# A change to a kernel

A Trainium2 kernel in Tile. Each change is traced through the code before it is run; then its result is given, and at the end why.

## The inputs

From the reference program:

~~~python
D_MODEL = 1024
BATCH = 1
SEQ = 256
DEPTH = 4
N_MIXERS = 3
HEAD_DIM = 64
PLE_DIM = 256
D_FF = 4 * D_MODEL
NORM_EPS = 1e-6
NEG_INF = -1e30
Q_BLOCK = 128
REL_BUCKETS = 32
REL_MAX_DIST = 128
REL_HEADS = D_MODEL // HEAD_DIM
DA_HEADS = D_MODEL // (2 * HEAD_DIM)
DA_IN = 3 * D_MODEL
NSA_HEADS = D_MODEL // HEAD_DIM
NSA_KV_GROUPS = 4
NSA_GROUP_SIZE = NSA_HEADS // NSA_KV_GROUPS
NSA_CMP_LEN = 32
NSA_CMP_STRIDE = 16
NSA_CMP_HIDDEN = 256
NSA_SEL_LEN = 64
NSA_TOP_N = 16
NSA_WINDOW = 512
NSA_Q_CHUNK = 64
NSA_FORCE_SCORE = 1e4
NSA_KV_DIM = NSA_KV_GROUPS * HEAD_DIM
NSA_IN = NSA_HEADS * HEAD_DIM + 6 * NSA_KV_DIM + 3 * NSA_HEADS
FOX_HEADS = D_MODEL // HEAD_DIM
FOX_IN = 3 * D_MODEL + FOX_HEADS
N_DA = (DEPTH + 2) // 3
N_NSA = (DEPTH + 1) // 3
N_FOX = DEPTH // 3
DEPTH_2 = 2
A_WIDTH = D_MODEL // 2
A_HEADS = A_WIDTH // HEAD_DIM
DILATED_BRANCHES = ((128, 1), (512, 4), (2048, 16))
BLOCK = 128
B_WIDTH = D_MODEL // 2
B_GROUPS = 4
CHUNK = 128
CONV_WIDTH = 31
def setup_inputs(seed=0):
    out = dict(first_inputs(seed))
    for name, value in second_inputs(seed + 1).items():
        if name != "x":
            out[name + "_2"] = value
    return out
def setup_inputs(seed=0):
    import zlib
    import numpy as np
    out = dict(_drawn_inputs(seed))
    spreads = {}
    factors = {'da_subln': 2.967,
     'rel_bias_2': 8.0,
     'norm1_g_2': 4.989,
     'norm2_g_2': 4.582,
     'b_ada_2': 5.853,
     'ev_gmlp_ln_g_2': 8.0,
     'ev_gmlp_ln_b_2': 8.0,
     'ev_b_s_2': 8.0,
     'od_b_dw_2': 30.737,
     'od_conv_ln_g_2': 8.0,
     'od_conv_ln_b_2': 39.389,
     'moe_b_group_2': 8.0,
     'moe_b_router_2': 8.0}
    for name, (base, spread) in spreads.items():
        noise = np.random.default_rng([zlib.crc32(name.encode()), seed]).standard_normal(out[name].shape)
        drawn = base * np.exp(spread * noise) if base else spread * noise
        out[name] = __import__('jax').numpy.asarray(drawn.astype(out[name].dtype))
    for name, factor in factors.items():
        out[name] = (out[name] * factor).astype(out[name].dtype)
    return out
~~~

## The kernel

This version passes the check below. Parts that the changes do not touch are left out, as marked.

~~~python
import math
from contextlib import ExitStack, contextmanager
from itertools import cycle, repeat
import numpy as np
import concourse.bass as bass
import concourse.tile as tile
from concourse import mybir
from concourse._compat import with_exitstack
F32 = mybir.dt.float32
F32R = mybir.dt.float32r
BF16 = mybir.dt.bfloat16
I32 = mybir.dt.int32
# ... lines 13 to 32 left out
class Net:
# ... lines 34 to 91 left out
    def pipeline(self, items, stages, us):
        state = [None] * len(items)
        for t in range(len(items) + len(stages) - 1):
            todo = [(t - k, f) for k, f in enumerate(stages) if f is not None and 0 <= t - k < len(items)]
            for i, f in todo:
                state[i] = f(items[i], state[i])
                self.fill(us / len(todo))
# ... lines 99 to 376 left out
        return self.toeplitz("T1", 4 * c)
    def toeplitz(self, name, h0):
        t = self.tm([128, 4, 256])
        M = self.tables[name, h0 // 4]
        self.nc.sync.dma_start(t, bass.AP(tensor=M.tensor, offset=M.offset + 127,
                                          ap=[[384, 128], [128 * 385, 4], [1, 256]]))
        return t
    def proj_a(self, xT, w, c0, scale=1.0, perm=False, ntile=4, outs=None):
        u = w if outs else self.unit(w, c0, perm=perm)
        res = []
        for b in range(0, ntile, 2):
            p = self.pB([128, 2, S])
            for j in range(2):
                yield from self.mm_a(p[:, j], xT, u, b + j)
            t = outs[b // 2] if outs else self.one([128, 2, S], "qk", bufs=self.bq)
            self.nc.scalar.mul(t, p, scale)
            res.append(t)
        return res
    def proj_2(self, xT, w, c0, scale=1.0):
        u = [self.piece(w[:, c0:c0 + 256])]
        p = self.pB([128, 2, S])
        for j in range(2):
            yield from self.mm_a(p[:, j], xT, u, j)
        t = self.one([128, 2, S], "qk", bufs=self.bq)
        self.nc.scalar.mul(t, p, scale)
        return t
    def out_proj(self, oT, get, h, parts=(0, 1), y=None):
        first = y is None
        y = y or self.wide()
        for i, k in enumerate(parts):
            for u in range(2):
                yield from self.mm_b(y[u], oT, [get(k, u)], h, start=first and i == 0, stop=not first or i == 1)
        return y
    def values(self, xT, w, c0, n=D, later=False, early=None):
        uv = [early or self.begin_unit(w, c0)] + [self.unit(w, c0 + c) for c in range(512, n, 512)]
        V = [self.one([128, n], "val", bufs=2) for _ in range(2)]
        def part(h, u):
            p = self.pB([128, 512])
            yield from self.mm_b(p, xT, uv[u], h)
            self.nc.scalar.copy(V[h][:, HALVES[u]], p)
        for u in range(len(uv)):
            self.now(part(0, u))
        yield
        for u in range(len(uv) - later):
            self.now(part(1, u))
        return (V, part(1, len(uv) - 1)) if later else V
    def diff_attention(self, xT, oT, half, ia, lam_init):
        nc, v, a = self.nc, self.nc.vector, self.a
        w = a["da_w_in"][ia]
        V, rest = yield from self.values(xT, w, 2048, later=True)
        lq = self.a2([128, 4, 64])
        self.bcast(a["da_lambda"][ia].rearrange("a b -> (a b)"), 256, lq.rearrange("p a b -> p (a b)"))
        e = self.small([128, 2], "lame")
        for c in range(2):
            jk = self.a2([128, 64])
            v.scalar_tensor_tensor(jk, lq[:, 2 * c], 1.0, lq[:, 2 * c + 1], op0=OP.mult, op1=OP.mult,
                                   accum_out=e[:, c:c + 1])
        nc.scalar.activation(e, e, AF.Exp)
        nlam = self.one([128, 1], "nlam")
        v.tensor_sub(nlam, e[:, 1:2], e[:, 0:1])
        v.tensor_scalar(nlam, nlam, -lam_init, None, op0=OP.add)
        sg = self.one([128, 128], "subln")
        self.bcast(a["da_subln"][ia], 128, sg)
        v.tensor_scalar(sg, sg, 1.0 - lam_init, None, op0=OP.mult)
        q, k, T, O, sums = {}, {}, {}, {}, {}
        def load(c):
            if c < 4 and c not in q:
                q[c] = self.spawn(self.proj_2(xT, w, c * 256, -0.125))
                k[c] = self.spawn(self.proj_2(xT, w, 1024 + c * 256))
                if ia:
                    T[c] = self.toeplitz("T1", 4 * c)
                else:
                    T[c] = self.spawn(self.chunk(c))
        rows = lambda c: slice(c * 64, c * 64 + 64)
        def numerators(item, _):
            b, h, grp, then = item
            c = 2 * b + grp[0] // 2
            q_, k_ = self.finish(q[c]), self.finish(k[c])
            if isinstance(T[c], Task):
                T[c] = self.finish(T[c])
            load(c + 1)
            if c == h == 0 and grp[0] == 0:
                self.fill(1.5)
            if c == 3 and h == 0:
                half(-2)
            res = self.scores(
                h, grp,
                lambda i, e: q_[rows(e), i % 2, h * 128:(h + 1) * 128],
                lambda i, e: k_[rows(e), i % 2],
                lambda i, e: T[c][:, 2 * (i % 2) + e, (1 - h) * 128:])
            for t in (q[then], k[then]):
                self.finish(t)
            return res
        def transposed(item, state):
            b, h, grp, _ = item
            s, l = state
            n, nk = len(grp), h + 1
            if grp[0] == 0:
                sums[b, h] = self.small([128, 4], "rl0")
            rl, f = self.small([128, n, 2], "drl"), self.small([128, n], "df")
            v.reciprocal(rl, l)
            self.tick(1)
            v.scalar_tensor_tensor(f, rl[:, :, 1], nlam, l[:, :, 0], op0=OP.mult, op1=OP.mult)
            v.tensor_copy(sums[b, h][:, grp[0]:grp[0] + n], rl[:, :, 0])
            self.tick(1)
            for i in range(n):
                v.scalar_tensor_tensor(s[:, i, 0], s[:, i, 1], f[:, i:i + 1], s[:, i, 0], op0=OP.mult, op1=OP.add)
            pt = self.pB([128, n * nk, 128])
            for i in range(n):
                for kt in range(nk):
                    nc.tensor.transpose(pt[:, i * nk + kt], s[:, i, 0, kt * 128:(kt + 1) * 128], self.ident)
            self.clock += 0.22
            aT = self.one([128, 2, 128], "aT", bufs=3)
            nc.scalar.copy(aT, pt)
            return aT
        def weighed(item, aT):
            b, h, grp, _ = item
            if b:
                self.finish(rest)
            if grp[0] == 0:
                O[b, h] = self.pB([128, 4, 128])
            o = O[b, h]
            nk = h + 1
            for i, hd in enumerate(grp):
                cs = slice((4 * b + hd) * 128, (4 * b + hd + 1) * 128)
                for kt in range(nk):
                    nc.tensor.matmul(o[:, hd], aT[:, i * nk + kt], V[kt][:, cs], start=kt == 0, stop=kt == nk - 1)
            self.clock += 0.43
            if grp[-1] != 3:
                return None
            ss = self.small([128, 4], "dss")
            for hd in range(4):
                jk = self.one([128, 128], "djk", BF16)
                nc.scalar.activation(jk, o[:, hd], AF.Square, accum_out=ss[:, hd:hd + 1])
            on = self.a2([128, 512])
            return on, self.aside(normed(o, on, ss, sums[b, h]))
        def normed(o, on, ss, rl0):
            v.tensor_tensor(ss, ss, rl0, OP.mult)
            yield
            v.tensor_tensor(ss, ss, rl0, OP.mult)
            yield
            r = yield from self.rsq_steps(ss, 1.0 / 128, 4)
            v.tensor_tensor(r, r, rl0, OP.mult)
            yield
            for hd in range(4):
                self.weighted = v.scalar_tensor_tensor(on[:, hd * 128:(hd + 1) * 128], o[:, hd], r[:, hd:hd + 1], sg,
                                                       op0=OP.mult, op1=OP.mult)
                yield
        def out(item, state):
            b, h, _, _ = item
            if state is not None:
                on, chain = state
                self.settle(chain)
                if b == h == 1:
                    self.fill(4)
                self.transpose_in(on, oT, h, 512, 4 * b)
                if b == 1:
                    half(h)
                elif h:
# ... lines 536 to 542 stand in the diff
        sc = [self.pB([128, n, kn]) for _ in range(2)]
        for j, i in enumerate(grp):
            for e in range(2):
                nc.tensor.matmul(sc[e][:, j], q(i, e), k(i, e)[:, :kn], start=True, stop=True)
        self.clock += 0.86
        s = self.a2([128, n, 2, kn])
        m = self.small([128, n, 2], "am")
        l = self.small([128, n, 2], "al")
        for j, i in enumerate(grp):
            for e in range(2):
                v.tensor_tensor_reduce(s[:, j, e], sc[e][:, j], table(i, e), 1.0, 3e38, OP.add, OP.min,
                                       m[:, j, e:e + 1])
                self.tick()
                nc.scalar.activation(s[:, j, e], s[:, j, e], AF.Exp, bias=m[:, j, e:e + 1], scale=-1.0,
                                     accum_out=l[:, j, e:e + 1])
        return s, l
    def turned(self, h, grp, s):
        nc = self.nc
        nk = h + 1
        pt = self.pB([128, 4, 128])
        for b in range(4):
            j, e, kt = b // (2 * nk), b // nk % 2, b % nk
            nc.tensor.transpose(pt[:, b], s[:, j, e, kt * 128:(kt + 1) * 128], self.ident)
        pT = self.a2([128, 4, 128])
        nc.scalar.copy(pT, pt)
        self.clock += 0.44
        return pT
    def weigh(self, h, grp, pT, v_, o):
        nk = h + 1
        for j, i in enumerate(grp):
            for kt in range(nk):
                for e in range(2):
                    self.nc.tensor.matmul(o(i, e), v_(i, e, kt), pT[:, (2 * j + e) * nk + kt],
                                          start=kt == 0, stop=kt == nk - 1)
        self.clock += 0.44
    def attention(self, blocks, load, v_, oT, half, us, rest=None):
        rows = lambda e: slice(64 * e, 64 * e + 64)
        O, loaded = {}, {0: load(0)}
        rest = rest and self.spawn(rest)
        def numerators(item, _):
            b, h, grp, then = item
            c = 2 * b + grp[0] // 2
            q, k, table = loaded[c]
            q_, k_ = self.finish(q), self.finish(k)
            if c + 1 < 2 * blocks and c + 1 not in loaded:
                loaded[c + 1] = load(c + 1)
            if c == 3 and h == 0:
                half(-2)
            res = self.scores(
                h, grp,
                lambda m, e: q_[rows(e), m % 2, h * 128:(h + 1) * 128],
                lambda m, e: k_[rows(e), m % 2],
                lambda m, e: table(h, m % 2, e))
            for t in loaded[then][:2]:
                self.finish(t)
            return res
        def transposed(item, state):
            s, l = state
            v = self.nc.vector
            v.reciprocal(l, l)
            self.weighted = v.tensor_tensor(s, s, l[:, :, :, None].to_broadcast(s.shape), OP.mult)
            return self.turned(item[1], item[2], s)
        def weighed(item, pT):
            b, h, grp, _ = item
            if b and rest:
                self.finish(rest)
            if grp[0] == 0:
                O[b, h] = self.pB([128, 4, 128])
            self.weigh(h, grp, pT, lambda m, e, kt: v_(b, m, e, kt), lambda m, e: O[b, h][rows(e), m])
            if grp[-1] == 3:
                self.into(oT, h, 4 * b, O[b, h])
                return True
        def out(item, done):
            b, h, _, _ = item
            if done:
                if b == blocks - 1:
                    half(h)
                elif h:
                    half(-1)
        self.pipeline(self.quads(blocks), [numerators, transposed, weighed, out], us)
    @staticmethod
    def quads(blocks):
        items = []
        for b in range(blocks):
            first = [(b, 0, (0, 1)), (b, 1, (0,))]
            if b < blocks - 1:
                items += first + [(b, 1, (1,)), (b, 0, (2, 3))]
            else:
                items += first + [(b, 0, (2, 3)), (b, 1, (1,))]
            items += [(b, 1, (2,)), (b, 1, (3,))]
        of = [2 * b + g[0] // 2 for b, _, g in items]
        return [i + (t,) for i, t in zip(items, of[1:] + of[-1:])]
# ... lines 635 to 702 left out
    def nsa_attention(self, xT, oT, half):
# ... lines 704 to 804 left out
        def numerators(item, _):
            gp, h, br, grp = item
# ... lines 807 to 809 left out
            return self.scores(
                h, grp,
# ... lines 812 to 814 left out
        def transposed(item, state):
            gp, h, br, grp = item
# ... lines 817 to 824 left out
            for j, r in enumerate(grp):
# ... lines 826 to 829 left out
            return self.turned(h, grp, s)
        def weighed(item, pT):
            gp, h, br, grp = item
            if br == 0 and grp[0] == 0:
# ... lines 834 to 843 left out
            for j, r in enumerate(grp):
# ... lines 845 to 851 left out
        def out(item, _):
            gp, h, br, _ = item
            if gp == 1 and br == 2:
                half(h)
            elif br == 2 and h == 0:
                half(-2)
# ... lines 858 to 860 left out
        self.pipeline(items, [numerators, transposed, weighed, out], 1.4)
    def fox_attention(self, xT, oT, half):
# ... lines 863 to 891 left out
        self.attention(2, load, lambda b, m, e, kt: V[kt][:, (8 * b + 2 * m + e) * 64:(8 * b + 2 * m + e + 1) * 64],
                       oT, half, 4.0, rest)
# ... lines 894 to 1035 left out
    def even_mixer(self, xT, oT, half):
# ... lines 1037 to 1048 left out
        def part(h):
            done[h] = done.get(h, 0) + 1
            if done[h] == 2:
                half(h)
# ... lines 1053 to 1097 left out
    def odd_mixer(self, xT, oT, half):
# ... lines 1099 to 1215 left out
        def weighed(*ms):
# ... lines 1217 to 1227 left out
        for f, ms, us in ((scores, (0,), 0), (scores, (1,), 0), (keep, (0, 1), 3), (scores, (2,), 3),
                          (between, (0, 1), 2), (scores, (3,), 0), (weighed, (0, 1), 1), (keep, (2, 3), 3),
                          (between, (2, 3), 4), (weighed, (2, 3), 0)):
# ... lines 1231 to 1235 left out
        half(-3)
# ... lines 1237 to 1260 left out
        for h in range(2):
            self.transpose_in(y[h], oT, h, 512, 0, 0.5)
            half(h)
# ... lines 1264 to 1314 left out
        R.ones, R.before = [], []
        before = self.t2([128, 128])
        nc.gpsimd.memset(before, 1.0)
        nc.gpsimd.affine_select(before, before, pattern=[[1, 128]], compare_op=OP.is_gt, fill=0.0, base=0,
                                channel_multiplier=-1)
# ... lines 1320 to 1793 left out
    def mixed(self, mix, oT, w, order=(0, 1)):
# ... lines 1795 to 1805 left out
        def half(h):
            if h == -3:
                tasks[0] = tasks[1] = self.spawn(together())
            elif h < 0:
                tasks[h % 2] = self.spawn(self.out_proj(oT, get, h % 2, order[:1]))
            elif h == 0:
                if 0 in tasks:
                    y = self.finish(tasks[0])
                    if 1 in tasks and tasks[1] is tasks[0]:
                        y = y[0]
                    tasks[0] = self.spawn(self.out_proj(oT, get, 0, order[1:], y))
                else:
                    tasks[0] = self.spawn(self.out_proj(oT, get, 0, order))
        self.half, self.ahead = half, lambda k: [get(k, u) for u in range(2)]
# ... lines 1820 to 1826 left out
        return (self.finish(tasks[0]), begin,
                lambda y, u: self.now(self.mm_b(y[u], oT, [get(order[1], u)], 1, start=False)))
    def first_layer(self, i, mix, oT, w_out, after):
        nc, v = self.nc, self.nc.vector
        ng = self.a["norm_g"][i]
        xg, r2 = {}, {}
        y, begin, end = self.mixed(mix, oT, w_out)
        raws = [self.load(self.a["mlp_w1"][i, k * 512:(k + 1) * 512, :512]) for k in range(2)]
        mT = self.xT_new()
        if i == 3:
            self.pools = ExitStack()
            self.rt = self.pools.enter_context(self.tc.tile_pool(name="rt", bufs=1, reuse_waits="tile"))
        with self.phase(f"mlp{i}", 4, 4):
            g1, g2 = self.bcast(ng[1]), self.bcast(ng[2])
            gg = self.tm()
            with self.behind(self.weighted):
                v.tensor_tensor(gg, g1, g2, OP.mult)
                for h in range(2):
                    xg[h] = self.tm()
                    for n in HALVES:
                        v.tensor_tensor(xg[h][:, n], self.x[h][:, n], g2[:, n], OP.mult)
            def enter(y, h):
                r = self.rstd(y)
                for n, yn in zip(HALVES, y):
                    t = self.t2([128, 512])
                    v.scalar_tensor_tensor(t, yn, r, gg[:, n], op0=OP.mult, op1=OP.mult)
                    v.tensor_add(xg[h][:, n], xg[h][:, n], t)
                return r
            def update(y, h, r):
                for n, yn in zip(HALVES, y):
                    v.scalar_tensor_tensor(yn, yn, r, g1[:, n], op0=OP.mult, op1=OP.mult)
                    v.tensor_add(self.x[h][:, n], self.x[h][:, n], yn)
                r = self.rstd([self.x[h]])
                r2[h] = self.one([128, 1], f"r2{h}")
                v.tensor_tensor(r2[h], r, r, OP.mult)
            r0 = enter(y, 0)
            y1 = begin()
            for u in range(2):
                end(y1, u)
            pc = self.piece(self.a["ple_w"][i])
            u1 = [self.high(raw, 4 * k) for k, raw in enumerate(raws)]
            with self.behind(self.weighted):
                for u, raw in zip(u1, raws):
                    self.low(u, raw)
            self.transpose_in(xg[0], mT, 0)
            pT = self.ple_in(i)
            r1 = enter(y1, 1)
            self.ple_proj(pc, pT)
            last = self.transpose_in(xg[1], mT, 1)
            with self.behind(*last):
                update(y, 0, r0)
                update(y1, 1, r1)
            g3 = self.bcast(ng[3])
            Y, last = self.mlp(i, mT, u1)
            if i == 3:
                self.router_loads()
            xT = self.xT_new()
            y = [self.wide(), self.wide()]
            self.post_norm(Y[0], g3, 0, r2[0])
            with self.behind(*last):
                ug = [self.unit_apart(self.a["ple_gate_w"][i], 0)]
            for h in range(2):
                last = self.transpose_in(self.x[h], xT, h)
                if h == 0:
                    with self.behind(*last):
                        ug.append(self.unit(self.a["ple_gate_w"][i], 512))
                    self.post_norm(Y[1], g3, 1, r2[1])
                for u in range(2):
                    self.now(self.mm_b(y[h][u], xT, ug[u], h))
        after(lambda h: self.gated(y[h], h, i == 3))
    def store(self, h):
        self.nc.sync.dma_start(self.out[0, h * 128:(h + 1) * 128, :], self.x[h])
    def run(self, stop=None, start=0):
        a = self.a
        self.constants()
        self.leak, self.tables = 0.2, {}
        self.step(self.spawn(self.bias_table(a["rel_bias"], a["bucket_1"], 16, "T1")))
        self.spawn(self.ada_setup())
        li = lambda i: 0.8 - 0.6 * math.exp(-0.3 * i)
        done = lambda h: self.half(h)
# ... lines 1907 to 1916 stand in the diff
        def mixer(n, hT, oT):
            make, _, bufs, lows = layers[n]
            with self.phase(f"mix{n}", *bufs):
                self.lows = cycle(lows)
                yield from make(hT, oT)
                self.lows = repeat(self.nc.vector)
        state = {}
        def enter(n, update=None):
            if n == 5:
                hT, x1 = update
            else:
                hT = self.xT_new()
            oT = self.xT_new()
            if n == 4:
                self.routing = [self.router(l, *loaded) for l, loaded in enumerate(self.loaded)]
            if n < 4:
                g = self.bcast(a["norm_g"][n, 0])
                pre = lambda h: self.normed(g, h)
            else:
                if n == 4:
                    G, sh = self.mod_row(0, 1), self.mod_row(0, 0)
                    pre = lambda h: self.modulated(G, sh, h)
                else:
                    mix = mixer(n, hT, oT)
                    next(mix)
                    self.whole(self.modulated_in(hT, 1, x1))
                    return mix, oT
            mix, self.begin_unit = mixer(n, hT, oT), self.unit_apart if n == 4 else self.unit
            for h in range(2):
                if update:
                    update(h)
                if h:
                    x1, _ = pre(h)
                else:
                    xn, last = pre(h)
                    done = last
                    self.transpose_in(xn, hT, 0)
            with self.behind(done):
                next(mix)
            self.hold = self.transpose_in(x1, hT, 1)
            return mix, oT
        def after(n):
            def f(update):
                if n == stop:
                    for h in range(2):
                        update(h)
                        self.store(h)
                else:
                    state["mix"] = enter(n + 1, update)
            return f
        state["mix"] = enter(start)
        for n in range(start, 6):
            mix, oT = state["mix"]
            if n < 4:
                self.first_layer(n, mix, oT, layers[n][1], after(n))
            else:
                self.second_layer(n - 4, mix, oT, after(n))
            if stop == n:
                return
@with_exitstack
def net_kernel(ctx, tc, a, out, stop=None, start=0):
    Net(ctx, tc, a, out).run(stop, start)
def _bucket_onehot(max_dist):
    d = 255 - np.arange(256)
    big = 16 + (np.log(np.maximum(d, 1) / 16.0) / math.log(max_dist / 16) * 16).astype(np.int32)
    b = np.where(d < 16, d, np.minimum(big, 31))
    return (np.arange(32)[:, None] == b[None, :]).astype(np.float32)
def layout(inputs):
    arrays = {k: np.ascontiguousarray(v) for k, v in inputs.items()}
    arrays["bucket_1"] = _bucket_onehot(128)
    arrays["bucket_2"] = _bucket_onehot(2048)
    d = 255 - np.arange(256)
    n = (d <= 128).astype(np.int32) + (d % 4 == 0) + (d % 16 == 0)
    lc = np.where(n > 0, -np.log(np.maximum(n, 1)), BIG).astype(np.float32)
    arrays["branches"] = np.ascontiguousarray(np.broadcast_to(lc, (8, 256)))
    arrays["giota16"] = np.ascontiguousarray(np.broadcast_to(np.array(GROUPS)[np.arange(16) // 4], (128, 16)).astype(np.float32))
    arrays["iota16"] = np.ascontiguousarray(np.broadcast_to(np.arange(16, dtype=np.float32), (128, 16)))
    row, col = np.arange(60)[:, None], np.arange(128)[None, :]
    same = (row % 15) == (col % 16)
    arrays["nsa_sel"] = np.stack(
# ... lines 1997 to 2011 left out
~~~

## The check

Each version is built for the chip and then run in the instruction-level simulator with its race detector on. The run must end, and the outputs must be finite and agree with the reference within bounds. A version can fail by a data race, a semaphore race, a deadlock, NaN or inf, wrong values, a read of memory that it has not written, or a refusal by the build. The simulator fills memory that was never written with NaN and refuses most reads of bytes that still belong to an earlier tile. Tile gives a tile its slot at its first write; tiles of one tag take their slots in the order in which the code first writes them, while other ready work may be reordered; a deadlock over slots is found when the kernel is built.

## Change 1, to the kernel above

~~~diff
--- before.py
+++ after.py
@@ -536,7 +536,7 @@
                     half(-1)
         load(0)
         rest = self.spawn(rest)
-        self.pipeline(self.quads(2), [numerators, transposed, weighed, None, out], 2.2)
+        self.pipeline(self.quads(2), [numerators, None, transposed, weighed, None, out], 2.2)
     def scores(self, h, grp, q, k, table):
         nc, v = self.nc, self.nc.vector
         kn, n = 128 * (h + 1), len(grp)
@@ -1907,10 +1907,10 @@
         da = lambda ia, i: (lambda hT, oT: self.diff_attention(hT, oT, done, ia, li(i)))
         vector = self.nc.vector
         layers = [
-            (da(0, 0), a["da_w_out"][0], (0, 0, 5, 8), (vector,)),
+            (da(0, 0), a["da_w_out"][0], (0, 0, 6, 8), (vector,)),
             (lambda hT, oT: self.nsa_attention(hT, oT, done), a["nsa_w_out"][0], (0, 3, 5, 4), (vector,)),
             (lambda hT, oT: self.fox_attention(hT, oT, done), a["fox_w_out"][0], (0, 3, 6, 7), (vector,)),
-            (da(1, 3), a["da_w_out"][1], (0, 0, 5, 8), (vector,)),
+            (da(1, 3), a["da_w_out"][1], (0, 0, 6, 8), (vector,)),
             (lambda hT, oT: self.even_mixer(hT, oT, done), None, (0, 4, 6, 4), (vector,)),
             (lambda hT, oT: self.odd_mixer(hT, oT, done), None, (0, 10, 1, 4), (vector,)),
         ]
~~~

### Trace

1. The diff, hunk by hunk.
 - Hunk 1: the `diff_attention` stages become `[numerators, None, transposed, weighed, None, out]`. Touched: lifetimes of `s` and `l` (tags behind `a2` and `"al"`), the trip on which `out` writes `oT`, and the order against `half(-2)`.
 - Hunk 2, `da(0, 0)` row: third phase number 5 to 6.
 - Hunk 2, `da(1, 3)` row: the same. The phase body, which maps these numbers to pools, is left out.

2. The pipeline by hand. `state[i]` survives a None stage, since only non-None stages enter `todo`. On trip t the order is numerators(t), transposed(t-2), weighed(t-3), out(t-5), with `self.fill(us / len(todo))` after each. Before the change it was t, t-1, t-2, t-4. Trips go from 12+5-1=16 to 12+6-1=17.

3. Does each item get its own result? numerators returns `(s, l)`, None leaves it, transposed unpacks it at t-2, weighed gets `aT`, None leaves `(on, chain)`, out unpacks it. The data handoff holds on the first trip (only item 0 numerators) and on the last (t=16, out(11)).

4. Items from `quads(2)`: 0 (0,0,(0,1)); 1 (0,1,(0,)); 2 (0,1,(1,)); 3 (0,0,(2,3)); 4 (0,1,(2,)); 5 (0,1,(3,)); 6 (1,0,(0,1)); 7 (1,1,(0,)); 8 (1,0,(2,3)); 9 (1,1,(1,)); 10 (1,1,(2,)); 11 (1,1,(3,)).

5. Do the `a2` tiles run out? `s` is at most [128,2,2,128] or [128,1,2,256], 2048 bytes a partition. At t=8, s8 is first written while s6 and s7 await transposed and on3 awaits out: four live. Then on5 comes in weighed(5) with s7, s8 and on3: four. At t=9, s9 meets s7, s8, on5: four. If the third number is this pool's count, six covers it, and one more slot is 2 KiB. The mapping is unseen.

6. Does `"al"` run out? l(t), l(t-1), l(t-2) are live at once, three where there were two. The count inside `small` is left out, so this stays open. `am` is consumed within `scores`.

7. PSUM: the `sc` tiles are consumed inside `scores`. O[0,0] runs from weighed(0) to the chain of item 3, as before relative to weighed. `aT` with `bufs=3` keeps the same spacing from transposed to weighed. None of these three lengthens.

8. Who writes `oT` before its first read? The writer is `self.transpose_in(on, oT, h, 512, 4 * b)` in out, only when `state is not None`, hence for items with `grp[-1] == 3`: 3, 5, 8, 11. Item 3 writes h=0, blocks from 0; it is the very first write of `oT`.

9. A reader is started in numerators: `if c == 3 and h == 0: half(-2)`. With `c = 2 * b + grp[0] // 2`, item 8 gives c=2+1=3 and h=0. In `half`, h=-2 gives `tasks[0] = self.spawn(self.out_proj(oT, get, 0, order[:1]))`, which is `mm_b(y[u], oT, ..., h)` on the first four blocks of row half 0, exactly item 3's output.

10. Trips for these two: item 8's numerators runs at t=8. out(3) ran at t=3+4=7 before the change, and now runs at t=3+5=8. On trip 8 numerators is first in `todo` and out(3) is last. So the spawn now comes before the write is issued.

11. Can the spawned task still be delayed past out(3)? `spawn` need not run it at once. Between them stand the four `self.tick()` calls of `scores` for grp (2,3), three fills of 2.2/4=0.55, and the ticks of transposed(6). The q, k of c=3 are finished by item 7's `then` of 3. `rest` may still be queued, as weighed(6), which finishes it, is on trip 9; it was spawned before the pipeline. In layer 0 `ada_setup` may also stand in the queue. The scheduling bodies are left out, so the exact step is unseen, yet nothing printed holds the task back for out(3).

12. Would dependency tracking repair the order? It tracks accesses as issued: a matmul issued before the transpose's copy is a read with no earlier writer. The semaphores would then put the write after the read. out(5), for h=1, runs at t=10, so nothing has given `oT` any data by trip 8.

13. The other callers that spawn a reader: `half(-1)` follows its own transpose in out(5); `half(0)` at t=13 follows item 8's transpose. Both remain in order.

14. Ranking: the `"al"` slot count would act at item 2 but rests on unseen lines. The order inversion of `half(-2)` against out(3) is visible in printed lines, in both layers 0 and 3. Forecast: `out_proj` reads `oT` before anything wrote it, a read of unwritten memory.

Verdict before the run: it reads memory that it has not written, or goes out of bounds (chance of passing: 12 in 100).

### Result

The version read memory that it had not written, or went out of bounds.

~~~text
RuntimeError: Attempt to read data for sbuf tensor xTh_92 (id: 15) accessed memory that's uninitialized
~~~

## Trying a fix

Steps 9 to 12 found it: `xTh_92` is likely the `oT` half that `half(-2)`'s `out_proj` reads before `out` of item 3 fills it. The spawn must follow that `transpose_in`. Issuing it in `out`, like `half(-1)`, ties it to the write at any stage depth.

~~~diff
--- before.py
+++ after.py
@@ -458,6 +458,4 @@
             if c == h == 0 and grp[0] == 0:
                 self.fill(1.5)
-            if c == 3 and h == 0:
-                half(-2)
             res = self.scores(
                 h, grp,
@@ -533,6 +531,6 @@
                 if b == 1:
                     half(h)
-                elif h:
-                    half(-1)
+                else:
+                    half(h - 2)
         load(0)
         rest = self.spawn(rest)
~~~

Item 3 now gives `half(-2)` and item 5 `half(-1)`, each right after its own `transpose_in`; items 8 and 11 keep `half(0)` and `half(1)`. The spawn moves only from the start to the end of trip 8, so no tile is added. The build reached the simulator, which speaks for the slot counts, but the task's matmuls and weight loads now interleave later in unseen scheduling code, and later faults may have been hidden. Chance of passing: 87 in 100.

The patched version passed the check.

The run passed in the simulator; the patched version was not run on a chip. It cures the fault: the extra stage and both counts of 6 stay, and `half(-2)` now follows item 3's write by construction. With the extra stage that write itself stands in the last call of trip 8, so a spawn at the start of the trip could not have been right. No run tested the counts apart from the stage. That `xTh_92` is `oT` was a guess at a left-out line, which the pass bears out.

## Why change 1 failed

The rule, from the code and the message: dependency tracking works on accesses in the order in which they are issued. A read issued before any writer of its bytes has nothing to wait for, so no semaphore can supply the data.

Before the change `out` of item 3 ran on trip 7, one trip ahead of item 8's `numerators`, and only that lead protected these lines. A chip would be harmed as well (not run): the projection would multiply whatever the slot held.

The trace in hindsight. The forecast was right, and steps 8 to 12 reach the real cause, with step 10 deciding it. Its trips hold on recount: 7 before the change and 8 after it for `out` of item 3, against 8 for item 8's `numerators`. Step 11 rested on the left-out bodies of `spawn`, `tick` and `fill`; the message, with the pass of a patch that moves only these calls, settles that the read came first. Step 9's claim that `mm_b` reads the first four blocks also rests on an unseen body. The slot doubts of steps 5 and 6 are settled for the build and the simulator, since the patched version keeps the extra stage and the counts of 6.

To carry over. When a stage is added to a software pipeline, recompute the trip and the order within the trip of every side call placed in an early stage, such as one that spawns a reader, against the late stage that writes its data.
